# A change to a kernel

A Trainium2 kernel in raw Bass. Each change is traced through the code before it is run; then its result is given, and at the end why.

## The inputs

From the reference program:

~~~python
D_MODEL = 1024
BATCH = 1
SEQ = 512
DEPTH = 1
D_CONV = D_MODEL
CONV_K = 3
HEAD_DIM = 64
N_HEADS = D_MODEL // HEAD_DIM
N_KV_HEADS = 4
GROUP = N_HEADS // N_KV_HEADS
D_ATTN = N_HEADS * HEAD_DIM
D_KV = N_KV_HEADS * HEAD_DIM
WINDOW = 128
BLOCK = 128
ROPE_THETA = 10000.0
D_FF = 2816
N_MOD = 9
EPS = 1e-6
ADA_INIT = 0.5
NEG_INF = -1e30
IN_SPLITS = [D_CONV, D_CONV, D_CONV, D_ATTN, D_KV, D_KV, D_MODEL, D_MODEL]
IN_OFFSETS = [int(o) for o in np.cumsum(IN_SPLITS)[:-1]]
D_IN = int(sum(IN_SPLITS))
MIX_WIDTH = D_MODEL
NSA_WIDTH = MIX_WIDTH // 2
NSA_HEAD_DIM = 64
NSA_HEADS = NSA_WIDTH // NSA_HEAD_DIM
NSA_KV_HEADS = 2
NSA_GROUP = NSA_HEADS // NSA_KV_HEADS
NSA_KV_WIDTH = NSA_KV_HEADS * NSA_HEAD_DIM
CMP_STRIDE = 16
CMP_BLOCK = 2 * CMP_STRIDE
CMP_HIDDEN = 4 * NSA_HEAD_DIM
SEL_BLOCK = 64
N_SELECT = 16
WINDOW_2 = 512
Q_BLOCK = 128
FORCED_SCORE = 1.0e4
MLSTM_WIDTH = MIX_WIDTH - NSA_WIDTH
MLSTM_HEADS = 4
MLSTM_V_DIM = MLSTM_WIDTH // MLSTM_HEADS
def setup_inputs(seed=0):
    out = dict(first_inputs(seed))
    for name, value in second_inputs(seed + 1).items():
        if name != "x":
            out[name + "_2"] = value
    return out
def setup_inputs(seed=0):
    import zlib
    import numpy as np
    out = dict(_drawn_inputs(seed))
    spreads = {}
    factors = {'g_ffn1': 4.738,
     'sinks': 8.0,
     'g_ffn2': 4.909,
     'cmp_pos_k_2': 52.788,
     'cmp_pos_v_2': 7.582,
     'conv_b_2': 6.631,
     'mlstm_norm_2': 3.897,
     'mix_norm_post_2': 3.607,
     'xattn_norm_pre_2': 4.443,
     'mem_norm_2': 2.742,
     'xattn_norm_post_2': 13.285,
     'ffn_norm_pre_2': 11.202,
     'ffn_norm_post_2': 22.535}
    for name, (base, spread) in spreads.items():
        noise = np.random.default_rng([zlib.crc32(name.encode()), seed]).standard_normal(out[name].shape)
        drawn = base * np.exp(spread * noise) if base else spread * noise
        out[name] = __import__('jax').numpy.asarray(drawn.astype(out[name].dtype))
    for name, factor in factors.items():
        out[name] = (out[name] * factor).astype(out[name].dtype)
    return out
~~~

## The kernel

This version passes the check below. Parts that the changes do not touch are left out, as marked.

~~~python
from contextlib import ExitStack
import numpy as np
import concourse.bass as bass
from concourse import mybir
F32 = mybir.dt.float32
F32R = mybir.dt.float32r
ALU = mybir.AluOpType
ACT = mybir.ActivationFunctionType
AX = mybir.AxisListType.X
P = 128
S = 512
D = 1024
DT = D // P
NT = S // P
# ... lines 15 to 74 left out
def build(nc, ten):
    ctx = ExitStack()
    with ctx:
# ... lines 78 to 100 left out
        zeros = sb("zeros", [P, 256])
        c_act = sb("c_act", [P, DT])
        ones = sb("ones", [P, P])
# ... lines 104 to 111 left out
        square_pair = sb("square", [P, 2, S])
        square = [square_pair[:, k, :] for k in range(2)]
        sumsq = sb("sumsq", [P, S])
# ... lines 115 to 120 left out
        ps = ctx.enter_context(nc.psum_tensor("ps", [P, 8, S], F32))
# ... lines 122 to 162 left out
        with ExitStack() as s:
# ... lines 164 to 172 left out
            aT = sumsq[:].rearrange("p (i n) -> p i n", n=P)
# ... lines 174 to 191 left out
            with ExitStack() as t:
# ... lines 193 to 195 left out
                square4 = [*square, *normed]
# ... lines 197 to 213 left out
        scratch = nc.dram_tensor("bias_rows", (8, P, NDIST), F32, kind="Internal").ap()
# ... lines 215 to 234 left out
        sq_ready, sumsq_step = sem("sq_ready"), sem("sumsq_step")
# ... lines 236 to 244 left out
        relb_ready, brow_sum, brow_copied = sem("relb_ready"), sem("brow_sum"), sem("brow_copied")
# ... lines 246 to 285 left out
        items += [("cross", h, pair, 0) for h in range(4) for pair in range(2)]
# ... lines 287 to 343 left out
        def _(sp):
# ... lines 345 to 374 left out
            sp.wait_ge(brow_copied, 8)
# ... lines 376 to 407 left out
        def _(pe):
            norms, halves = [0], [0]
            def mm(out, lhsT, rhs, start=True, stop=True):
                return nc.tensor.matmul(out, lhsT, rhs, start=start, stop=stop)
# ... lines 412 to 432 left out
            def last_block(b, hi, lo, tiles=DT, offset=0, begin=None):
# ... lines 434 to 436 left out
                for u in range(2):
                    cut = slice(u * P, u * P + P)
                    out = ps[:, 2 * k + u, :]
                    for t in range(tiles):
                        if u == 1 and t == tiles - 2:
                            (begin or begin_stats)()
# ... lines 443 to 461 left out
            def keep_warm(n):
                for _ in range(n):
                    mm(ps[:, 6, 0:P], ones[:], zeros[:, 0:P])
            def add_columns(src, blocks=NT, stop=False):
                for i in range(blocks):
                    last = mm(ps[:, 4, i:i + 1], src[:, i * P:i * P + P], ones[:, 0:1], False,
                              stop and i == blocks - 1)
                return last
            def begin_stats(blocks=NT):
                mm(ps[:, 4, 0:blocks], zeros[:, 0:P], ones[:, 0:blocks], True, False)
                pe.wait_ge(sumsq_step, 5 * (norms[0] + 1))
                add_columns(sumsq, blocks)
            def begin_stats_alone():
                nn = norms[0]
                mm(ps[:, 4, 0:NT], zeros[:, 0:P], ones[:, 0:NT], True, False)
                for t in range(6):
                    pe.wait_ge(sq_ready, DT * nn + t + 1)
                    last = add_columns(square[t % 2] if t else sumsq)
                    if t:
                        last.then_inc(sumsq_step, 1)
            def end_sums(blocks=NT):
                nn = norms[0]
                pe.wait_ge(sq_ready, DT * nn + DT - 1)
                add_columns(square[0], blocks)
                pe.wait_ge(sq_ready, DT * nn + DT)
                add_columns(square[1], blocks, stop=True).then_inc(ms_ready, 1)
# ... lines 488 to 493 left out
            def stats(blocks=NT, begun=False):
                if not begun:
                    begin_stats(blocks)
# ... lines 497 to 499 left out
            def begin_two_stats():
                mm(ps[:, 4, 0:2 * NT], zeros[:, 0:P], ones[:, 0:2 * NT], True, False)
                pe.wait_ge(sumsq_step, 5 * (norms[0] + 1))
                add_columns(sumsq)
                pe.wait_ge(gsum_step, 5)
                for i in range(NT):
                    mm(ps[:, 4, NT + i:NT + i + 1], gsum[:, i * P:i * P + P], ones[:, 0:1], False, False)
            def two_stats():
                nn = norms[0]
                for e in range(2):
                    pe.wait_ge(sq_ready, DT * nn + DT - 1 + e)
                    for i in range(NT):
                        last = mm(ps[:, 4, i:2 * NT:NT], square[e][:, i * P:i * P + P], gfinal2[:, e, :],
# ... lines 513 to 521 left out
            def ada_columns(g):
                pe.wait_ge(ada_step, DT * (g + 1))
                for j in range(DT):
                    last = mm(ps[:, 7, g * DT + j:g * DT + j + 1], ada_acc[g % 2][:, j * P:j * P + P],
                              ones[:, 0:1])
# ... lines 527 to 613 left out
                        else:
                            i = 2 * n + a
                            cut = slice(i * P, i * P + P)
                            for e in range(2):
                                t = 2 * j + e
                                last = mm3(out, qx_hi[:, t, cut], qx_lo[:, t, cut], mn_hi[:, t, :],
                                           mn_lo[:, t, :], e == 0, e == 1)
                    last.then_inc(scores_ready, 1)
                def turn(g):
                    pe.wait_ge(probs_ready, g + 1)
                    if g > g0:
                        pe.wait_ge(pt_ready, g)
                    for a in range(2):
                        for k, w in key_tiles(g):
                            last = nc.tensor.transpose(turned_to(g, w, k + P)[:, a, k:],
                                                       sc(g)[:, a, k:k + w], ident)
                    last.then_inc(turned, 1)
                def product(g):
                    ph, j, n, br = items[g]
                    pe.wait_ge(pt_ready, g + 1)
                    if ph == "cross":
                        if n == 0 and j >= 2:
                            pe.wait_ge(out_lo, outs_before[g] - 2)
                        for a in range(2):
                            m = (2 * n + a) * P
                            for e in range(2):
                                for i in range(2):
                                    f = j * 256 + e * P
                                    last = mm(ps[:, sums_bank(g) + e, m:m + P], vx[:, i, f:f + P],
                                              pt(g)[:, a, i * P:i * P + P], i == 0, i == 1)
                        last.then_inc(pv_done, 1)
                        return
                    if n == 0 and br == 0 and ph == "sparse":
                        pe.wait_ge(out_lo, outs_before[g])
                    elif n == 0 and br == 0 and j >= 2:
                        pe.wait_ge(out_lo, outs_before[g] - 1)
                    tiles = key_tiles(g)
                    for i, (k, w) in enumerate(tiles):
                        for a in range(2):
                            out = ps[64 * a:64 * a + 64, sums_bank(g), n * P:n * P + P]
                            if ph == "local":
                                f = (j // 4) * P + 64 * a
                                v = v1[:, (n - 1 if n else 0) + i, f:f + 64]
                                start, stop = i == 0, i == len(tiles) - 1
                            elif br == 0:
                                v = vcmp[0:w, 64 * a:64 * a + 64]
                                start, stop = True, False
                            else:
                                f = (br - 1) * P + 64 * a
                                v = vv[:, i, f:f + 64]
                                start, stop = False, br == 2 and i == len(tiles) - 1
                            last = mm(out, v, pt(g)[0:w, a, k:k + P], start, stop)
                    last.then_inc(pv_done, 1)
                scores(g0)
                for r in first_parts(g0):
                    part(r)
                if items[g0][0] == "sparse":
                    pe.wait_ge(block_used, used(AT["nqb"]))
                if items[g0][0] == "local":
                    pe.wait_ge(block_used, used(AT["v"]))
                scores(g0 + 1)
                scores(g0 + 2)
                for g in range(g0, g1):
                    if g + 3 < g1:
                        scores(g + 3)
                    parts = fill_parts(g) if fill is not None else []
                    for r in parts:
                        part(r)
                    if parts:
                        turn(g)
                    if g > g0:
                        product(g - 1)
                    if not parts:
                        turn(g)
                product(g1 - 1)
            for k in range(START):
                pe.wait_ge(filled, 1)
                mm(ps[:, 6, k:k + 1], ones[:], ones[:, 0:1]).then_inc(block_done, 1)
            pe.wait_ge(sel_in, 32)
            pe.wait_ge(relb_ready, 1)
            for pair in range(4):
                if pair >= 2:
                    pe.wait_ge(brow_copied, 2 * pair - 2)
                k = 4 * (pair % 2)
                for first, end in ((0, S), (S, NDIST)):
                    for u in range(2):
                        rows = slice(64 * u, 64 * u + 33)
# ... lines 701 to 708 stand in the diff
            ada_columns(0)
            pe.wait_ge(ident_in, 16)
            pe.wait_ge(rinv_ready, 1)
            for i in range(NT):
                last = mm(ps[:, 5, i * P:i * P + P], rinv[:, i:i + 1].to_broadcast([P, P]), ident)
            last.then_inc(rstd_ready, 1)
            norms[0] += 1
            keep_warm(4 * WARM)
            ada_columns(1)
            keep_warm(5 * WARM)
            ffn(0, AT["ffn1"], 0)
            act = [(act_hi, act_lo)] * 2
            stats(begun=True)
            with pe.Fori(0, 6) as i:
                for k in range(2):
                    block_fm(AT["conv"] // 2 + i, k, act, (act_ready, 8))
            mix = [(act_hi, act_lo), (hid_hi, hid_lo)]
            with pe.Fori(0, 4) as i:
                for k in range(2):
                    block_fm(AT["zconv"] // 2 + i, k, mix, (hid_ready, FT))
            def rotate(r, k):
                pe.wait_ge(unrot_ready, r + 1)
                pe.wait_ge(consts_in, 16)
                if r:
                    pe.wait_ge(rope_done, r)
                for u in range(2):
                    last = mm(ps[:, 4 + u, :], const("rot"), unrot[k][:, u, :])
                last.then_inc(rot_sum, 1)
            for r in range(5):
                b = AT["q"] + r
                block_fm(b // 2, b % 2, act)
                if r:
                    rotate(r - 1, (b - 1) % 2)
            block_tm(AT["v"] // 2, 1, act_hi, act_lo, between=lambda: rotate(4, 0))
            pe.wait_ge(qk_lo, 5)
            attention(0, L1, AT["za"])
            pe.wait_ge(out_lo, outs_before[L1])
            with pe.Fori(0, 2) as i:
                for k in range(2):
                    block_fm(AT["attnproj"] // 2 + i, k, [(hid_hi, hid_lo)] * 2)
            for q in range(3):
                block_fm(AT["out1"] // 2 + q // 2, q % 2, act, (act_ready, 16))
            last_block(AT["out1"] + 3, act_hi, act_lo)
            stats(begun=True)
            ffn(1, AT["ffn2"], 24, begin=begin_two_stats)
            two_stats()
            block_fm(AT["kvc"] // 2, 0, act, (act_ready, 32))
            pe.wait_ge(split_lo, AT["misc"] + 1)
            pe.wait_ge(block_used, used(AT["misc"]) - START)
            for t in range(DT):
                mm(ps[:, 2, :], w_hi[1][:, t, 0:P], act_hi[:, t, :], t == 0, False)
                mm(ps[:, 2, :], w_hi[1][:, t, 0:P], act_lo[:, t, :], False, False)
                last = mm(ps[:, 2, :], w_lo[1][:, t, 0:P], act_hi[:, t, :], False, t == DT - 1)
            last.then_inc(block_done, 1)
            def shift_forget():
                pe.wait_ge(block_used, used(AT["misc"]))
                mm(ps[0:P - FROW, 6, :], ident[:, FROW:P], irow[:]).then_inc(mp.sem, mp.one("shift"))
            block_tm(AT["vv"] // 2, 0, act_hi, act_lo, between=shift_forget)
            wait(ca, "gsig")
            wait(md, "nabs")
            for i in range(NT):
                last = nc.tensor.transpose(ps[:, 6, i * P:i * P + P], gsig[:, i * P:i * P + P], ident)
            last.then_inc(cp.sem, cp.one("gateT"))
            pe.wait_ge(block_used, used(AT["kvc"]))
            for u in range(2):
                last = mm(ps[:, 4 + u, :], const("swap"), kvc[:, u, :])
            last.then_inc(cp.sem, cp.one("swap"))
            block_fm(AT["kk"] // 2, 1, act)
            wait(md, "a")
            for i in range(NT):
                last = nc.tensor.transpose(ps[:, 7, i * P:i * P + P], irow[:, i * P:i * P + P], ident)
            last.then_inc(mp.sem, mp.one("aT"))
            block_fm(AT["nqa"] // 2, 0, act)
            block_fm(AT["mq"] // 2, 1, act)
            def compress(e):
                wait(cd, f"lo{e}")
                for half in range(2):
                    b = CMP[2 * e + half]
                    pe.wait_ge(split_lo, b + 1)
                    for t in range(DT):
                        j, k = 8 * half + t, b % 2
                        out = ps[0:62, 4 + e, 0:256]
                        mm(out, cb_hi[e][:, j, :], w_hi[k][:, t, :], j == 0, False)
                        mm(out, cb_lo[e][:, j, :], w_hi[k][:, t, :], False, False)
# ... lines 793 to 843 left out
            def maximum(h, bank):
                row = slice(32 * h, 32 * h + 1)
                mm(ps[:, bank, :], ones[row, :], frow[row, :]).then_inc(mp.sem, mp.one(f"max{h}"))
            def sum_squares(h):
                wait(ma, f"square{h}")
                mm(ps[32 * h:32 * h + 32, 2, :], ones[:, 0:32], square4[h]) \
# ... lines 850 to 855 left out
            for s in steps8:
# ... lines 857 to 865 left out
                for c in (2 * s, 2 * s + 1):
                    h, kb, e = mlstm_item(c)
                    mm(ps[32 * h:32 * h + 32, 7, kb * P:S], ones[:, 0:32], wt[c % 4][:, kb * P:S],
# ... lines 869 to 922 left out
            for q in range(8):
# ... lines 924 to 930 left out
                if q == 3:
                    begin_stats()
# ... lines 933 to 949 left out
        def _(act):
# ... lines 951 to 968 left out
            def squares(t, src, n=S):
                nn = norms[0]
                if t == 0:
                    if nn:
                        act.wait_ge(ms_ready, nn)
                    fn(sumsq[:, 0:n], src, ACT.Square).then_inc(sq_ready, 1)
                    norms[0] += 1
                    return
                nn -= 1
                if t == DT - 2:
                    fn(warm[:], eps[:, 0:1], ACT.Sqrt)
                if t >= 3 or nn:
                    act.wait_ge(sumsq_step, 5 * nn + max(0, t - 2))
                fn(square[t % 2][:, 0:n], src, ACT.Square).then_inc(sq_ready, 1)
# ... lines 983 to 1012 left out
                        fn(silu[k][:], ps[:, 2 * k, :], ACT.Silu).then_inc(silu_ready, 1)
                    peeled = int(second_split and third == 0)
                    for k in range(2 * peeled):
                        step(0, k)
                    with act.Fori(peeled, n // 2) as i:
                        for k in range(2):
                            step(i, k)
                    s += n // 2
                    if third < 2:
                        with act.Fori(0, 2) as i:
                            for k in range(2):
                                hi(s + i + k, 1 - k)
                    else:
                        residual_squares(2 * s, source, gained=gained)
            def residual_squares(b0, source, gained=False):
                for q in range(4):
                    b = b0 + q
                    hi_next(b)
                    if q == 3:
                        count["half"] += 1
                        act.wait_ge(half_used, count["half"])
                        squares(6, source[:, 6, :])
                    act.wait_ge(block_used, used(b))
                    for t in (2 * q, 2 * q + 1):
                        if t != 6:
                            squares(t, source[:, t, :])
                        if gained:
                            gained_squares(t, source[:, t, :])
            def attention(g0, g1, fill=None):
                def exps(g):
                    act.wait_ge(negmax_ready, g + 1)
                    nk = nkeys(g)
                    for a in range(2):
                        last = fn(sc(g)[:, a, 0:nk], sc(g)[:, a, 0:nk], ACT.Exp,
                                  bias=nmx[g % 3][:, a:a + 1], accum_out=den[g % 3][:, a:a + 1])
                    if items[g][0] == "local":
                        last = fn(sinke[g % 3][:], sinkd[g % 3][:], ACT.Exp)
                    last.then_inc(exp_done, 1)
                def copy(g):
                    act.wait_ge(turned, g + 1)
                    if g - g0 >= 2:
                        act.wait_ge(pv_done, g - 1)
                    rows, width = min(nkeys(g), P), P * len(key_tiles(g))
                    fn(pt(g)[0:rows, :, 0:width], turned_to(g, rows, width)).then_inc(pt_ready, 1)
                def outs(g):
                    target = {"local": hid_hi, "sparse": nq_hi, "cross": act_hi}[items[g][0]]
                    for t, bank in out_tiles(g):
                        act.wait_ge(pv_done, g + 1)
                        fn(target[:, t, :], ps[:, bank, :]).then_inc(out_hi, 1)
                def hi_quarter(r):
                    m, quarter = divmod(r, 8)
                    if quarter < 4:
                        p, k = divmod(fill + m + 1, 2)
                        if quarter == 0:
                            act.wait_ge(raw_in[k], 16 * (p + 1))
                            act.wait_ge(block_done, 2 * p + k + 1)
                        cut = slice(2 * quarter, 2 * quarter + 2)
                        last = fn(w_hi[k][:, cut, :], raw[k][:, cut, :])
                        if quarter == 3:
                            last.then_inc(split_hi, 1)
                exps(g0)
                for r in first_parts(g0):
                    hi_quarter(r)
                for g in range(g0, g1):
                    if g + 1 < g1:
                        exps(g + 1)
                    copy(g)
                    if g > g0:
                        outs(g - 1)
                    if fill is not None:
                        for r in fill_parts(g):
                            hi_quarter(r)
                    if items[g] == ("sparse", 2, 3, 0):
                        act.wait_ge(block_used, used(AT["mo"] + 1))
                        fn(mo[:], mo[:], ACT.Sigmoid).then_inc(ca.sem, ca.one("mo"))
                outs(g1 - 1)
            act.dma_start(cols[:], ten["cols"]).then_inc(cols_in, 16)
            act.dma_start(selector[0:33, :], ten["selector"]).then_inc(sel_in, 16)
            act.wait_ge(cols_in, 16)
            fn(c_act[:], col("c", 0, DT), ACT.Silu).then_inc(c_ready, 1)
            def bias_rows(pair):
                act.wait_ge(brow_sum, pair + 1)
                for u in range(2):
# ... lines 1096 to 1113 stand in the diff
                half = slice(4 * u, 4 * u + 4)
                fn(w_hi[0][:, half, :], raw[0][:, half, :]).then_inc(split_hi if u else first_hi, 1)
            def second_hi(t):
                if t == 0:
                    act.wait_ge(raw_in[1], 16)
                if t < 4:
                    pair = slice(2 * t, 2 * t + 2)
                    fn(w_hi[1][:, pair, :], raw[1][:, pair, :]).then_inc(split_hi if t == 3 else second_quarter, 1)
            act.wait_ge(mods_ready, 1)
            prenorm(mods[:, 0:8], after=second_hi)
            ffn(AT["ffn1"], x, second_split=True)
            take_root()
            act.wait_ge(mods_ready, 2)
            prenorm(mods[:, 24:32])
            for i in range(4):
                for u in range(2):
                    b = AT["conv"] + 3 * i + u
                    hi_next(b)
                    act.wait_ge(block_done, done(b))
                    fn(cgate[u][:], ps[:, 2 * (b % 2), :]).then_inc(cgate_ready, 1)
                hi_next(b + 1)
            with act.Fori(0, 4) as i:
                for k in range(2):
                    hi(AT["zconv"] // 2 + i + k, 1 - k)
                    act.wait_ge(block_done, 2 * i + AT["zconv"] + k + START + 1)
                    fn(sig[k][:], ps[:, 2 * k, :], ACT.Sigmoid).then_inc(sig_ready, 1)
            def rotated_high(r):
                act.wait_ge(rope_done, r + 1)
                source = q1[:, 2 * r:2 * r + 2, :] if r < 4 else q1[:, 0:2, :]
                target = hid_hi[:, 2 * r:2 * r + 2, :] if r < 4 else k1_hi[:]
                fn(target, source).then_inc(qk_hi, 1)
            for r in range(5):
                b = AT["q"] + r
                hi_next(b)
                act.wait_ge(block_done, done(b))
                if r == 0:
                    act.wait_ge(block_used, used(b - 1))
                if r >= 2:
                    act.wait_ge(rot_sum, r - 1)
                fn(unrot[b % 2][:], ps[:, 2 * (b % 2):2 * (b % 2) + 2, :],
                   scale=HD ** -0.5 if r < 4 else 1.0).then_inc(unrot_ready, 1)
                if r:
                    rotated_high(r - 1)
            hi_next(AT["v"])
            rotated_high(4)
            attention(0, L1, AT["za"])
            count["half"] += 4
            hi_next(AT["attnproj"])
            act.wait_ge(block_used, used(AT["attnproj"] - 1))
            fn(q1[:], q1[:], ACT.Sigmoid).then_inc(sig_ready, 1)
            def merged_high(q):
                act.wait_ge(merged_ready, q + 1)
                for t in (2 * q, 2 * q + 1):
                    fn(act_hi[:, t, :], y[:, t, :]).then_inc(merged_hi, 1)
            for q in range(1, 4):
                hi_next(AT["attnproj"] + q)
                merged_high(q - 1)
            merged_high(3)
            residual_squares(AT["out1"], x)
            take_root()
            prenorm(mods[:, 48:56])
            ffn(AT["ffn2"], x, gained=True)
            act.wait_ge(twosum_ready, 1)
            fn(root[:], twosum[:], ACT.Sqrt, scale=1.0 / D).then_inc(root_ready, 1)
            prenorm()
            hi_next(AT["kvc"])
            hi_next(AT["misc"])
            hi_next(AT["vv"])
            act.wait_ge(block_used, used(AT["misc"]))
            fn(gsig[:], irow[:], ACT.Sigmoid).then_inc(ca.sem, ca.one("gsig"))
            wait(md, "nabs")
            fn(square[1], square[0], ACT.Exp).then_inc(ma.sem, ma.one("exp"))
            wait(ma, "exp")
            fn(square[0], square[1], ACT.Ln, bias=ones[:, 0:1]).then_inc(ma.sem, ma.one("ln"))
            hi_next(AT["kk"])
            wait(cp, "gateT")
            fn(gT[:], ps[:, 6, :].rearrange("p (i n) -> p i n", n=P)).then_inc(ca.sem, ca.one("gT"))
            wait(cp, "swap")
            fn(kvs[:], ps[:, 4:6, :]).then_inc(ca.sem, ca.one("kvs"))
            act.wait_ge(block_done, done(AT["kk"]))
# ... lines 1194 to 1241 left out
            def head_square(h):
                wait(mp, f"value{12 + h if h >= 2 else 6 + h}")
                fn(square4[h], ps[:, 6 - 3 * (h % 2), :], ACT.Square) \
                    .then_inc(ma.sem, ma.one(f"square{h}"))
# ... lines 1246 to 1253 left out
                    wait(md, f"diag{h}")
                    if c >= 4:
                        wait(mp, f"value{c - 4}")
                    a = aT[:, kb, 32 * h:32 * h + 1]
                    last = fn(wt[c % 4][:, t0:t0 + P], diag[h][:, t0:t0 + P], ACT.Exp, bias=a)
                    if kb < NT - 1:
                        last = fn(wt[c % 4][:, t0 + P:S], nmax[h][:, t0 + P:S], ACT.Exp, bias=a)
                    last.then_inc(ma.sem, ma.one(f"w{c}"))
                if s in (1, 2):
                    negated(s + 1, 2)
                if s == 2:
                    wait(ma, "nmax3")
                if s == 4:
                    head_square(0)
                    head_square(1)
                if s == 5:
                    hi_next(AT["out2"])
            fn(warm[:], eps[:, 0:1], ACT.Sqrt)
            head_square(2)
            head_square(3)
            wait(mp, "rowsT")
            rows4 = ps[:, 4, :].rearrange("p (i n) -> p i n", n=P)[:, :, 0:P:32]
            fn(rootT[:], rows4, ACT.Sqrt).then_inc(ma.sem, ma.one("root"))
            for h in heads4:
                wait(md, f"m{h}")
                fn(act_hi[:, 4 + h, :], num[:, h, :]).then_inc(ma.sem, ma.one(f"hi{h}"))
            act.wait_ge(act_ready, 44)
            act.dma_start(mt[:], ten["mem"]).then_inc(mem_in, 16)
            act.wait_ge(mem_in, 16)
            for t in range(DT):
                squares(t, mt[:, t, :], MEM)
            hi_next(AT["out2"] + 1)
            take_root(MEM // P)
            def memory_high(t):
                act.wait_ge(normed_ready, count["normed"] + 1)
                fn(mn_hi[:, t, :], mem32[t % 2][:]).then_inc(mem_hi, 1)
                count["normed"] += 1
            act.wait_ge(block_used, used(AT["out2"]))
            squares(0, y[:, 0, :])
            squares(1, y[:, 1, :])
            for q in (1, 2):
                hi_next(AT["out2"] + q + 1)
                act.wait_ge(block_used, used(AT["out2"] + q))
                for t in (2 * q, 2 * q + 1):
                    squares(t, y[:, t, :])
                for t in range(4 * q - 4, 4 * q):
                    memory_high(t)
            count["half"] += 1
            act.wait_ge(half_used, count["half"])
            squares(6, y[:, 6, :])
            act.wait_ge(block_used, used(AT["out2"] + 3))
            squares(7, y[:, 7, :])
            hi_next(AT["memk"])
            take_root()
            for q in range(1, 8):
                hi_next(AT["memk"] + q)
                for t in ((), range(4), range(4, 6), range(6, 8))[q] if q < 4 else ():
                    act.wait_ge(x_ready, DT + t + 1)
                    squares(t, x[:, t, :])
                if q == 4:
                    take_root()
                if q >= 5:
                    prenorm(first=2 * q - 10, end=2 * q - 8)
            prenorm(first=6)
            for q in range(4):
                hi_next(AT["xq"] + q)
                pair = slice(2 * q, 2 * q + 2)
                fn(mn_hi[:, pair, :], kx[:, pair, :]).then_inc(qk_hi, 1)
                act.wait_ge(block_done, done(AT["xq"] + q))
                fn(qx_hi[:, pair, :], ps[:, 2 * (q % 2):2 * (q % 2) + 2, :],
                   scale=MEM ** -0.5).then_inc(qk_hi, 1)
            attention(L2, L3)
            residual_squares(AT["xo"], y)
            take_root()
            for t in range(DT):
                act.wait_ge(x_ready, 2 * DT + t + 1)
                squares(t, x[:, t, :])
            take_root()
            prenorm()
            ffn(AT["ffn3"], y)
# ... lines 1334 to 1340 stand in the diff
                nc.gpsimd.tensor_tensor(sumsq[:], sumsq[:], square[t % 2][:], ALU.add).then_inc(sumsq_step, 1)
            for t in range(4):
                pool.wait_ge(split_hi if t == 3 else second_quarter, 2 if t == 3 else t + 1)
                pair = slice(2 * t, 2 * t + 2)
                if t == 3:
                    pool.wait_ge(split_lo, 1)
                ins = nc.gpsimd.tensor_tensor(w_lo[1][:, pair, :], raw[1][:, pair, :],
                                              w_hi[1][:, pair, :].bitcast(F32), ALU.subtract)
                if t == 3:
                    ins.then_inc(split_lo, 1)
            def sum_square(t):
                pool.wait_ge(sq_ready, DT * XPRE_NORM + t + 1)
                if t > 1:
                    pool.wait_ge(sumsq_step, 5 * XPRE_NORM + t - 1)
                nc.gpsimd.tensor_tensor(sumsq[:], sumsq[:], square[t % 2][:], ALU.add).then_inc(sumsq_step, 1)
            def residual(t):
                pool.wait_ge(scaled_ready, t + 1)
                nc.gpsimd.tensor_tensor(x[:, t, :], x[:, t, :], normed[t % 2], ALU.add).then_inc(x_ready, 1)
            for t in range(4):
                residual(t)
            sum_square(1)
            sum_square(2)
            for t in (4, 5):
                residual(t)
            sum_square(3)
            sum_square(4)
            for t in (6, 7):
                residual(t)
            sum_square(5)
        @block.vector
        def _(dve):
            norms = [0]
            count = {"step": 0, "act32": 0, "silu": 0, "half": 0}
            v = nc.vector
            def wait(steps, name):
                dve.wait_ge(steps.sem, steps.at(name))
            def link(ins):
                ins.then_inc(v_step, 1)
                count["step"] += 1
                dve.wait_ge(v_step, count["step"])
            def lo(p, k):
                dve.wait_ge(split_hi, 2 * p + k + 1)
                if isinstance(p, int) and 2 * p + k == AT["misc"]:
                    for half in range(2):
                        last = v.tensor_tensor(gate_target(w_lo[k], half), gate_columns(raw[k], half),
                                               gate_target(w_hi[k], half).bitcast(F32), ALU.subtract)
                    last.then_inc(split_lo, 1)
                    return
                v.tensor_tensor(w_lo[k][:], raw[k][:], w_hi[k][:].bitcast(F32),
                                ALU.subtract).then_inc(split_lo, 1)
            def lo_next(b):
                if b + 1 < NB:
                    lo((b + 1) // 2, (b + 1) % 2)
            def banks(b):
                return ps[:, 2 * (b % 2):2 * (b % 2) + 2, :]
            def add_squares(t, n=S):
                nn = norms[0]
                if t in (0, DT - 2, DT - 1):
                    return
                dve.wait_ge(sq_ready, DT * nn + t + 1)
                if t > 1:
                    dve.wait_ge(sumsq_step, 5 * nn + t - 1)
                v.tensor_tensor(sumsq[:, 0:n], sumsq[:, 0:n], square[t % 2][:, 0:n],
                                ALU.add).then_inc(sumsq_step, 1)
            def add_gained(t):
                if t in (0, DT - 2, DT - 1):
                    return
                dve.wait_ge(gsq_ready, t + 1)
                if t > 1:
                    dve.wait_ge(gsum_step, t - 1)
                v.tensor_tensor(gsum[:], gsum[:], gsquare[t % 2][:], ALU.add).then_inc(gsum_step, 1)
            def invert_root(blocks=NT):
                norms[0] += 1
                dve.wait_ge(root_ready, norms[0])
                v.reciprocal(rinv[:, 0:blocks], root[:, 0:blocks]).then_inc(rinv_ready, 1)
            def invert(blocks=NT):
                invert_root(blocks)
                dve.wait_ge(rstd_ready, norms[0])
            def prenorm_pair(gain, first):
                for t in range(first, first + 2):
# ... lines 1421 to 1626 left out
            def attention(g0, g1, fill=None, take_half=None):
                def bias(g):
# ... lines 1629 to 1633 left out
                    for a in range(2):
# ... lines 1635 to 1640 left out
                        else:
                            add = zeros[:, 0:nk]
# ... lines 1643 to 1717 left out
            v.memset(ones[:], 1.0)
            v.memset(zeros[:], 0.0)
# ... lines 1720 to 1724 left out
            for h in range(8):
                rows = slice(64 * (h % 2), 64 * (h % 2) + 33)
                last = v.tensor_scalar(relb[rows, h, :], ones[rows, :], rel[rows, h:h + 1], None,
# ... lines 1728 to 1805 left out
            def rotated_low(r):
                dve.wait_ge(qk_hi, r + 1)
                if r < 4:
                    pair = slice(2 * r, 2 * r + 2)
                    v.tensor_tensor(hid_lo[:, pair, :], q1[:, pair, :], hid_hi[:, pair, :].bitcast(F32),
# ... lines 1811 to 1902 left out
            v.scalar_tensor_tensor(out=square[0], in0=frow[:], scalar=-1.0, in1=frow[:],
# ... lines 1904 to 1908 left out
            v.scalar_tensor_tensor(out=frow[:], in0=frow[:], scalar=0.0, in1=square[0],
                                   op0=ALU.min, op1=ALU.subtract).then_inc(md.sem, md.one("lf"))
            wait(md, "lf")
            v.tensor_tensor_scan(square[1], frow[:], frow[:], 0.0, ALU.add, ALU.min) \
# ... lines 1913 to 1915 left out
            v.tensor_tensor(irow[:], irow[:], square[1], ALU.subtract) \
# ... lines 1917 to 1965 left out
            v.scalar_tensor_tensor(out=irow[:], in0=frow[:], scalar=-1.0, in1=square[1],
# ... lines 1967 to 2010 left out
            def head_sum(h):
                wait(ma, f"square{h}")
# ... lines 2013 to 2115 left out
            for q in range(4):
                b = AT["xq"] + q
                lo_next(b)
                pair = slice(2 * q, 2 * q + 2)
                dve.wait_ge(qk_hi, 8 + 2 * q + 1)
                v.tensor_tensor(mn_lo[:, pair, :], kx[:, pair, :], mn_hi[:, pair, :].bitcast(F32),
                                ALU.subtract).then_inc(qk_lo, 1)
                dve.wait_ge(qk_hi, 8 + 2 * q + 2)
                v.scalar_tensor_tensor(out=qx_lo[:, pair, :], in0=banks(b), scalar=MEM ** -0.5,
                                       in1=qx_hi[:, pair, :].bitcast(F32), op0=ALU.mult,
# ... lines 2126 to 2145 left out
def tiles(w):
    rows, n = w.shape
    out = np.zeros((P, DT, n), w.dtype)
    out[:, :rows // P] = w.reshape(rows // P, P, n).transpose(1, 0, 2)
    return out
def weight_blocks(a):
# ... lines 2152 to 2184 left out
    misc = np.zeros((D, 2 * P), nq.dtype)
# ... lines 2186 to 2209 left out
def columns(a):
    out = np.zeros((P, NCOL), np.float32)
# ... lines 2212 to 2228 left out
def constants():
    out = np.zeros((P, NCONST), np.float32)
# ... lines 2231 to 2234 left out
    rot = np.zeros((P, P))
# ... lines 2236 to 2251 left out
def bias_selector():
# ... lines 2253 to 2259 left out
    out = np.zeros((33, NDIST), np.float32)
# ... lines 2261 to 2287 left out
~~~

## The check

Each version is built for the chip and then run in the instruction-level simulator with its race detector on. The run must end, and the outputs must be finite and agree with the reference within bounds. A version can fail by a data race, a semaphore race, a deadlock, NaN or inf, wrong values, a read of memory that it has not written, or a refusal by the build. The simulator fills memory that was never written with NaN and refuses most reads of bytes that still belong to an earlier tile.

## Change 1, to the kernel above

~~~diff
--- before.py
+++ after.py
@@ -701,8 +701,12 @@
                         last = mm(ps[:, k + 2 * u + first // S, 0:end - first],
                                   relb[rows, 2 * pair + u, :], selector[rows, first:end])
                 last.then_inc(brow_sum, 1)
-            pe.wait_ge(brow_copied, 8)
-            begin_stats()
+            mm(ps[:, 4, 0:NT], zeros[:, 0:P], ones[:, 0:NT], True, False)
+            pe.wait_ge(sumsq_step, 2)
+            add_columns(sumsq)
+            for t in range(3, DT - 2):
+                pe.wait_ge(sq_ready, t + 1)
+                add_columns(square[t % 2]).then_inc(sumsq_step, 1)
             pe.wait_ge(sq_ready, DT)
             add_columns(square[0])
             add_columns(square[1], stop=True).then_inc(ms_ready, 1)
@@ -1096,18 +1100,17 @@
                     k = 4 * (pair % 2) + 2 * u
                     fn(biasrow[2 * pair + u][:], ps[:, k:k + 2, :].rearrange("p a n -> p (a n)")[:, 0:NDIST]) \
                         .then_inc(brow_copied, 1)
+            bias_rows(0)
             act.wait_ge(x_in, 16)
-            for t in range(3):
+            squares(0, x[:, 0, :])
+            squares(1, x[:, 1, :])
+            bias_rows(1)
+            squares(2, x[:, 2, :])
+            bias_rows(2)
+            squares(3, x[:, 3, :])
+            bias_rows(3)
+            for t in range(4, DT):
                 squares(t, x[:, t, :])
-            bias_rows(0)
-            squares(3, x[:, 3, :])
-            bias_rows(1)
-            squares(4, x[:, 4, :])
-            bias_rows(2)
-            squares(5, x[:, 5, :])
-            bias_rows(3)
-            squares(6, x[:, 6, :])
-            squares(7, x[:, 7, :])
             take_root()
             act.wait_ge(raw_in[0], 16)
             for u in range(2):
@@ -1334,7 +1337,7 @@
             take_root()
         @block.gpsimd
         def _(pool):
-            for t in range(1, DT - 2):
+            for t in range(1, 3):
                 pool.wait_ge(sq_ready, t + 1)
                 if t > 1:
                     pool.wait_ge(sumsq_step, t - 1)
~~~

### Trace

1. Hunks in order.
 - Tensor queue, after the four bias pairs: `pe.wait_ge(brow_copied, 8)` and `begin_stats()` go. A zero matmul into `ps[:, 4, 0:NT]`, a wait for `sumsq_step` 2, `add_columns(sumsq)`, and a loop over t = 3, 4, 5 adding `square[t % 2]` and incrementing `sumsq_step` come in. Touched: PSUM bank 4, `sumsq`, `square`, `sumsq_step`, `sq_ready`.
 - Scalar queue: the order of `bias_rows(0..3)` and `squares(0..7)` changes. Touched: banks 0 to 7, `biasrow`, `square`, `sumsq`, `brow_copied`, `sq_ready`.
 - GpSimd queue: the first sum loop shrinks from t = 1..5 to t = 1, 2. Touched: `sumsq`, `sumsq_step`.

2. `sumsq_step` counts. DT = 8. GpSimd: t = 1 waits `sq_ready` 2 and increments to 1; t = 2 waits `sq_ready` 3 and `sumsq_step` 1 and increments to 2. The tensor queue waits for 2, then increments at t = 3, 4, 5, giving 3, 4, 5. The total is 5, which matches later waits of the form `5 * (norms[0] + 1)` and `5 * XPRE_NORM + t - 1`. Could two engines' increments meet the wait for 2 in different ways? No: the tensor increments come only after that wait on its own queue, so 1 and 2 are always GpSimd's.

3. Scalar trips with nn = 0. `squares(0)` writes `sumsq` and gives `sq_ready` 1. `squares(1)` and `squares(2)` do not wait. `squares(3)` writes `square[1]` after `sumsq_step` 1, which says that GpSimd has read the t = 1 contents. `squares(4)` writes `square[0]` after 2, the t = 2 read. `squares(5)` writes `square[1]` after 3, the tensor queue's t = 3 read. `squares(6)` waits for 4, the t = 4 read, and `squares(7)` waits for 5, the t = 5 read. Reuse of `square` closes: each wait names the increment attached to the last reader.

4. Can `sumsq` be rewritten while the tensor queue reads it? GpSimd makes no third add in this norm. The next write is a later `squares(0)` behind `act.wait_ge(ms_ready, nn)`, and `ms_ready` follows on the same tensor queue. Closed.

5. Does the new scalar order cycle with the tensor queue? `bias_rows(0)` waits `brow_sum` 1, which pairs 0 and 1 reach without `brow_copied`, since the test is `if pair >= 2`. Pair 2 waits `brow_copied` 2, given by `bias_rows(0)`. Pair 3 waits 4, given by `bias_rows(1)`. `bias_rows(2)` and `(3)` then find `brow_sum` 3 and 4. `squares(3)` needs only GpSimd's first add. `squares(5)` needs the tensor queue past pair 3 and past `sq_ready` 4, already given by `squares(3)`. No cycle appears in these lines. The scalar queue's first `bias_rows(0)` comes before `act.wait_ge(x_in, 16)`, which reads nothing of `x`, so no read is moved ahead of its data.

6. Operands of the new matmuls: `zeros[:, 0:P]` and `ones[:, 0:NT]` are the ones `begin_stats` used, filled by the two vector memsets; the tensor queue has passed `pe.wait_ge(filled, 1)` and `pe.wait_ge(relb_ready, 1)` by now. The lines that increment those two are left out, so which memsets they cover cannot be read off here. `square[t % 2]` with slices of P columns is the form already used in the closing adds. The accumulation group opens with `start=True` and ends with `stop=True` in `add_columns(square[1], stop=True)`; the adds use start False. The columns 0 to 3 stay in one group.

7. Now the removed wait. What did `brow_copied` 8 protect? Pair 3 has k = `4 * (pair % 2)` = 4. Its outputs are `ps[:, k + 2 * u + first // S, 0:end - first]`: u = 0 gives banks 4 and 5, u = 1 gives banks 6 and 7. `bias_rows(3)` reads `ps[:, k:k + 2, :]` with k = `4 * (pair % 2) + 2 * u`, so for u = 0 it reads banks 4 and 5, from column 0 of bank 4 up to NDIST.
 The new `mm(ps[:, 4, 0:NT], zeros[:, 0:P], ones[:, 0:NT], True, False)` writes columns 0 to 3 of bank 4 on all 128 partitions, straight after pair 3's last matmul on the tensor queue.
 Question: does anything make it wait for the scalar copy of pair 3?

8. Waits ahead of the zero matmul on the tensor queue: the latest printed is pair 3's `pe.wait_ge(brow_copied, 2 * pair - 2)`, which is 4. Four increments are the two of `bias_rows(0)` and the two of `bias_rows(1)`. The copy at issue is increment 7, the u = 0 half of `bias_rows(3)`. The scalar side has `act.wait_ge(brow_sum, pair + 1)` = 4, attached to pair 3's last matmul. That orders the copy after pair 3's matmuls, and says nothing of the zero matmul behind them. `pe.wait_ge(sumsq_step, 2)` comes after the zero matmul, so it cannot hold it back.
 So the write and the read are unordered in both directions.

9. Timing on an ordinary schedule: after `brow_copied` 4 the scalar queue still has `squares(2)`, `bias_rows(2)`, and `squares(3)` before `bias_rows(3)`. The tensor queue has only pair 3's matmuls. The zero matmul would thus normally land before the copy, and `biasrow[6]` would take zeros in its first four columns; if they overlap, it is the bank collision that the Trainium skill's PSUM page describes, a TensorE write and a ScalarE read in one bank and quadrant at once. Either way the pair has no order.

10. Further writes to bank 4. `add_columns(sumsq)` needs only `sumsq_step` 2, which depends on `squares(2)`, ahead of `bias_rows(3)`; it is unordered too. The t = 3 add needs `sq_ready` 4 from `squares(3)`, also ahead of the copy. From t = 4 the wait is on `squares(4)`, queued behind the copies on the scalar engine. These adds put sums of squares in columns 0 to 3 of the same bank, so a late copy could even take nonzero sums.

11. Other users of the dropped wait. `ada_columns(0)` writes bank 7, and the rinv matmuls bank 5, both after `sq_ready` DT, which comes from `squares(7)`, behind all the copies on the scalar FIFO. The sync queue keeps `sp.wait_ge(brow_copied, 8)`. These places do not open a further fault.

12. Ranking. The counters, the square buffers and the queue order all hold. The unordered bank 4 access exists on every schedule, because no chain of semaphores joins `brow_copied` 7 to the zero matmul. Wrong bias values would follow only in the output comparison, later than the race detector. The forecast is a data race on PSUM bank 4 between the tensor engine's zero matmul and the scalar engine's copy of pair 3's first bias row.

Verdict before the run: it fails with a data race (chance of passing: 3 in 100).

### Result

The version failed with a data race.

~~~text
PsumBankConflict: PSUM bank conflict (core 0): Activation READ(ps) and the earlier PE WRITE(ps) both use PSUM bank 4, partitions 0-31, and nothing orders them: the earlier instruction is PE instruction #19 and engine Activation is only synchronized with PE instructions through #18.
Prior Instruction I-269 :  PE Matmult out=[dt.float32@ps_set+2048:[[4096, 128], [1, 4]]] in=[dt.float32@ones_set:[[128, 128], [1, 4]], dt.float32@zeros_set:[[256, 128], [1, 128]]] start_tensor_calc=True stop_tensor_calc=False tile_size=(128, 128) tile_position=(0, 0) 
Current Instruction I-8282 : ACT Activation wait:S[brow_sum]>=4 out=[dt.float32@biasrow6_set:[[640, 128], [1, 640]]] in=[dt.float32@ps_set+2048:[[4096, 128], [1, 640]], 0, 1, 0] func=ActivationFunctionType.Copy  update:S[brow_copied]++1
~~~

## Trying a fix

Steps 7 and 8 found this fault: the PE write I-269 is the zero matmul into bank 4, and I-8282 is the biasrow6 copy behind brow_sum 4. A repair can put that copy, brow_copied 7, before the matmul. The dropped wait for 8 does so.

~~~diff
--- before.py
+++ after.py
@@ -702,4 +702,5 @@
                                   relb[rows, 2 * pair + u, :], selector[rows, first:end])
                 last.then_inc(brow_sum, 1)
+            pe.wait_ge(brow_copied, 8)
             mm(ps[:, 4, 0:NT], zeros[:, 0:P], ones[:, 0:NT], True, False)
             pe.wait_ge(sumsq_step, 2)
~~~

The restored wait orders every bias copy before the zero matmul and the adds. The risk is a cycle, but bias_rows(3) needs only brow_sum 4 and, through squares(3), sumsq_step 1 from GpSimd; nothing before it needs a tensor add. sumsq_step still ends at 5, with the tensor increments behind the wait for 2. A fault in left-out lines remains possible but unlikely. Chance of passing: 93 in 100.

The patched version passed the check.

The pass confirms that restoring the wait removes the unordered access to bank 4; the patched version was not run on a chip. It cures the fault, with one count more than bank 4 needs. It gives up starting the zero matmul, the `sumsq` add and the t = 3 add ahead of pair 3's copies. The forecast's "needs only" is false: `act.wait_ge(x_in, 16)` also stands before `bias_rows(3)`.

## Why change 1 failed

A matmul that overwrites a bank must be ordered after the copy out of that bank, by a wait on its queue or a chain of semaphores: a wait on the copy's side for the earlier matmul orders the copy behind that matmul, and says nothing of a later one. In the first kernel `pe.wait_ge(brow_copied, 8)` stood before `begin_stats()`, and so before the first write to bank 4 after pair 3.

The fault could also show on a chip (not run): the Trainium skill's PSUM page gives an error and mostly wrong reads when such a pair overlaps, and without overlap a matmul landing first overwrites four bias columns.

The trace in hindsight. Steps 7 and 8 decided it, and both hold. Step 6 rests on left-out lines for what `filled` and `relb_ready` cover. The schedule in step 9, "would normally land before the copy", is a guess that fits the detector's order but is not a measured time. The further bank 4 adds of step 10 are real and unreported; the patched version has them behind the wait for 8. Its pass also supports the counting of steps 2, 3 and 5, which the patch leaves standing.

To carry over. When a wait is dropped to let PSUM work start earlier, list the banks that the last copies ahead of it still read, and check that a wait left in front of the first new write to those banks covers their semaphore counts, directly or through a chain of other semaphores.
